# A change to a kernel

A Trainium2 kernel in raw Bass for eight cores. Each change is traced through the code before it is run; then its result is given, and at the end why.

## The inputs

From the reference program:

~~~python
D_MODEL = 1024
BATCH = 8
SEQ = 2048
DEPTH = 1
DEC_BATCH = 128
DEC_SEQ = 4
PAST_LEN = 16384
PAGE_SIZE = 128
N_META = 16
POOL_WINDOWS = (2, 4, 8, 16)
N_POOL_GROUPS = len(POOL_WINDOWS)
POOL_W = D_MODEL // 2
POOL_GC = POOL_W // N_POOL_GROUPS
POOL_BUF = max(POOL_WINDOWS) - 1
CONV_W = D_MODEL - POOL_W
CONV_HEADS = 4
CONV_K = 3
CONV_BUF = CONV_K - 1
MIX_W = POOL_W + CONV_W
IN_W = POOL_W + 3 * CONV_W
D_FF = 4 * D_MODEL
EPS = 1e-6
kernel_name = "hymba_pool_shortconv_decode_step"
def setup_inputs(seed: int = 0) -> dict:
    key = jax.random.key(seed)
    ks = jax.random.split(key, 16)
    f32 = jnp.float32
    n = lambda k, s, sc: jax.random.normal(k, s, f32) * sc
    return {
        "x_prompt": n(ks[0], (BATCH, SEQ, D_MODEL), 1.0),
        "x_sample": n(ks[1], (DEC_BATCH, DEC_SEQ, D_MODEL), 1.0),
        "state_pool": n(ks[2], (DEPTH, DEC_BATCH, POOL_BUF, POOL_W), 1.0),
        "state_conv": n(ks[3], (DEPTH, DEC_BATCH, CONV_BUF, CONV_W), 1.0),
        "meta_tokens": n(ks[4], (N_META, D_MODEL), 1.0),
        "norm1_g": 1.0 + n(ks[5], (DEPTH, D_MODEL), 0.05),
        "w_in": n(ks[6], (DEPTH, D_MODEL, IN_W), D_MODEL ** -0.5),
        "pool_w": n(ks[7], (DEPTH, N_POOL_GROUPS, POOL_GC, POOL_GC), POOL_GC ** -0.5),
        "pool_scale": 1.0 + n(ks[8], (DEPTH, POOL_W), 0.1),
        "conv_w": n(ks[9], (DEPTH, CONV_K, CONV_W), CONV_K ** -0.5),
        "w_out": n(ks[10], (DEPTH, MIX_W, D_MODEL), MIX_W ** -0.5),
        "norm2_g": 1.0 + n(ks[11], (DEPTH, D_MODEL), 0.05),
        "w1": n(ks[12], (DEPTH, D_MODEL, D_FF), D_MODEL ** -0.5),
        "w2": n(ks[13], (DEPTH, D_FF, D_MODEL), D_FF ** -0.5),
        "final_g": 1.0 + n(ks[14], (D_MODEL,), 0.05),
    }
~~~

## The kernel

This version passes the check below. Parts that the changes do not touch are left out, as marked.

~~~python
import contextlib
import numpy as np
import concourse.bass as bass
import concourse.mybir as mybir
from concourse.bass_utils import run_bass_kernel_spmd
F32 = mybir.dt.float32
BF16 = mybir.dt.bfloat16
U8 = mybir.dt.uint8
ALU = mybir.AluOpType
AF = mybir.ActivationFunctionType
N_CORES = 8
D = 1024
# ... lines 13 to 20 left out
NG = len(PROMPT_COLS)
LAST = NG - 1
SKIP = tuple(NMETA if g == 0 else 0 for g in range(NG))
CSKIP = tuple(NMETA - 2 if g == 0 else 0 for g in range(NG))
SCOLS = tuple(NS if g == LAST else 0 for g in range(NG))
M_OUT = tuple(PROMPT_COLS[g] + SCOLS[g] for g in range(NG))
N_IN = tuple(SKIP[g] + M_OUT[g] for g in range(NG))
NB = max(N_IN)
H = 16
# ... lines 30 to 32 left out
TM = M_OUT[LAST] // 2
UP7 = tuple(range(2, 19))
DOWN7 = (1, 2, 3, 4, 6, 7, 8, 9, 11, 12, 13, 14, 16, 17)
# ... lines 36 to 41 left out
    def wait_ge(self, sem, count):
        if count > self.passed.get(id(sem), 0):
            self.queue.wait_ge(sem, count)
            self.passed[id(sem)] = count
def build_nc():
# ... lines 47 to 61 left out
    yg = [dout("y%d" % g, [4, 128, 2, M_OUT[g]] if g < LAST else [2, 2, 128, 4, TM]) for g in range(NG)]
# ... lines 63 to 98 left out
    WS = carve(4 * 4, F32)
# ... lines 100 to 114 left out
    carve(4 * M_OUT[LAST] * 4, F32)
    CV0 = carve(2 * NB * 4, F32, "p (t n) -> p t n", t=2, at=CV_OFF)
    CV1 = carve(2 * NB * 4, F32, "p (t n) -> p t n", t=2, at=UBS_OFF)
    CVL = carve(4 * M_OUT[LAST] * 4, F32, "p (t n) -> p t n", t=4, at=CV_OFF)
# ... lines 119 to 145 left out
    ASUM_OFF, XSUM_OFF, RT_OFF = CV_OFF, CV_OFF + 3 * HALF, CV_OFF + 6 * HALF
    RT = [carve(NB * 4, F32, at=RT_OFF + j * NB * 4) for j in range(4)]
# ... lines 148 to 156 left out
    TSQ = carve(2 * M_OUT[LAST] * 4, F32, "p (t n) -> p t n", t=2, at=RT_OFF)
# ... lines 158 to 164 left out
    def cvbuf(g, p):
        return CVL[:, 2 * p:2 * p + 2, :] if g == LAST else (CV0, CV1)[p]
# ... lines 167 to 174 left out
    def sums_at(off, g):
        h = M_OUT[g] // 2
        return [carve(4 * h * 2, BF16, "p (k n) -> p k n", k=4, at=off + j * 4 * h * 2) for j in range(4 if g == LAST else 3)]
    def xsums(i):
        t = sums_at(XSUM_OFF, i % NG)
        return {1: t[0], 2: t[1], 4: t[2], 3: t[3] if i % NG == LAST else xhalves(i % NG)[0][1]}
# ... lines 181 to 205 left out
    for i in range(NSTEP - 3):
        ROUND += [("D", i, u) for u in range(2)] if i in DOWN7 else [("d", i, p) for p in DORDER[i]]
# ... lines 208 to 212 left out
    for kind, g, p in ROUND:
        unit = (kind, g, p)
        if kind in "UD":
# ... lines 216 to 218 left out
            for first, q in BANKS[unit].items():
                BEFORE[unit + (first,)] = [held[q]] if q in held else []
                held[q] = unit + (first,)
# ... lines 222 to 233 left out
    def bank(kind, i, u, first):
        return psall[:, 512 * BANKS[kind, i, u][first]:512 * BANKS[kind, i, u][first] + M_OUT[i % NG]]
    def ups(i):
        return 2 * sum(j < i for j in UP7)
    def downs(i):
        return 2 * sum(j < i for j in DOWN7)
# ... lines 240 to 263 left out
    with contextlib.ExitStack() as st:
# ... lines 265 to 309 left out
        def lifted(n, q):
            return raised, 4 * (n - 1) + (11, 12, 22, 21).index(q) + 1
# ... lines 312 to 319 left out
        def emptied(kind, g, p, first=0):
            if kind == "U":
                n = ups(g) + p + 1
                return lifted(n, 21) if first == 1 else built(n, 12 if first == 5 else 11)
            if kind == "D":
                return added(downs(g) + p + 1, {1: 4, 5: 3, 2: 2}[first])
            if kind == "u":
                return (u_out_v, p + 1) if g == 0 else (u_taken, p + 1) if g == 1 else (u_out_a, 2 * (g - 2) + p + 1) if g < LAST else (us_out, p + 1)
            if kind == "c":
                return (c_out_v, 2 * g + p + 1) if g < 2 else (c_out_a, 2 * (g - 2) + p + 1) if g < LAST else (cs_out, p + 1)
# ... lines 330 to 348 left out
        def _(queue):
# ... lines 350 to 373 left out
            L = H + PROMPT_COLS[LAST]
# ... lines 375 to 390 left out
            for j in range(2):
                e.wait_ge(t_scaled, j + 1)
                queue.dma_start(out=yg[LAST][0, j], in_=OUT[0][:, 4 * j:4 * j + 4, :]).then_inc(y_out, 16)
            e.wait_ge(t_scaled, 3)
            queue.dma_start(out=yg[LAST][1, 0], in_=OUT[1][:, 0:4, :]).then_inc(y_out, 16)
# ... lines 396 to 401 left out
        def _(queue):
# ... lines 403 to 481 left out
            def mixed_chunk(g, k):
                if k == 0:
                    e.wait_ge(pool0_done, g + 1)
                    if g == LAST:
                        e.wait_ge(spool, 1)
                elif k < 4:
                    e.wait_ge(pool_done, 3 * g + k)
                    if g == LAST:
# ... lines 490 to 527 left out
            def product(kind, i, u, j, first, w, x, done):
                h, out = M_OUT[i % NG] // 2, bank(kind, i, u, first)
                for t in range(2):
                    for k in range(4):
                        ins = queue.matmul(out=out[:, t * h:(t + 1) * h], lhsT=rows(w, k)[:, t * 128:(t + 1) * 128], rhs=x[:, k, 0:h],
                                           start=(j == first and t + k == 0), stop=(t == 1 and k == 3), skip_group_check=True)
# ... lines 534 to 619 left out
            def tail_up(half, p):
                lo, h = half * TM, p // 2
                ps = claim("f", NSTEP - 1 + half, p)
                for t in range(2):
                    f = 2 * (p % 2) + t
                    for k in range(8):
                        ins = queue.matmul(out=ps[:, t, 0:TM], lhsT=W1H[1][h][:, k, f * 128:(f + 1) * 128], rhs=H2[LAST][:, k, lo:lo + TM],
# ... lines 627 to 719 left out
            for i in range(NSTEP - 3):
                if i in DOWN7:
# ... lines 722 to 816 left out
        def free_a2(e, i, p):
# ... lines 818 to 827 left out
            else:
                before = min(i, NSTEP - 1) - 2
                if before in DOWN7:
# ... lines 831 to 836 left out
        def _(queue):
# ... lines 838 to 909 left out
            def scan(g, c):
# ... lines 911 to 914 left out
                if g == 0:
                    e.wait_ge(scan0_done, c)
                    first = s[:, H - 1:H]
                else:
                    e.wait_ge(ws_kept, i - 2)
                    if g < LAST or c == 1:
                        e.wait_ge(ws_kept, i - 1)
                    e.wait_ge(pool_done, i - 1)
                    first = WS[:, c:c + 1]
                if g == LAST and c > 1:
                    e.wait_ge(spool, SPOOL[c])
                queue.tensor_tensor_scan(out=s[:, H:L], data0=u[:, H:L], data1=u[:, H - w:L - w], initial=first, op0=ALU.add, op1=ALU.subtract).then_inc(scan_done, 1)
# ... lines 927 to 933 left out
            def spool0():
# ... lines 935 to 937 left out
                queue.tensor_tensor(out=MD[0][:, 0, PROMPT_COLS[LAST]:M_OUT[LAST]], in0=UBS[:, 0, 224:288], in1=UBS[:, 0, 240:304], op=ALU.subtract).then_inc(spool, 1)
            def spool_end(c):
                levels = c + 1
                e.wait_ge(spool, SPOOL[c] + levels + 1)
                queue.tensor_tensor(out=MD[0][:, c, PROMPT_COLS[LAST]:M_OUT[LAST]], in0=PT[(levels - 1) % 2][:, 240:304], in1=PT[levels % 2][:, 240:304],
# ... lines 943 to 948 left out
            def conv_stap(c, j):
                n = PROMPT_COLS[LAST]
# ... lines 951 to 953 left out
            def y_out_pair(g, p):
                c0, n = 2 * p, M_OUT[g]
                e.wait_ge(b_full, 2 * g + p + 1)
                for c in (c0, c0 + 1):
                    e.wait_ge(tap[c], taps(g + 1))
                    if g == LAST:
# ... lines 960 to 986 left out
                e.wait_ge(spool, 16)
                e.wait_ge(pool_done, 15)
                e.wait_ge(y_done, 10)
                for done in (npp_out, nps_out, ncp_out, ncs_out):
                    e.wait_ge(done, 16)
            def weight_sum(dst, w, s1, s2, j):
                (a11, a12), (a21, a22) = w
                p, q, op = {1: (a21, a22, ALU.add), 2: (s1, a11, ALU.subtract), 4: (a12, s2, ALU.subtract), 3: (a11, a21, ALU.subtract)}[j]
                return queue.tensor_tensor(out=dst, in0=p, in1=q, op=op)
            def sum_w1(b, u, j):
                for h in range(2):
                    e.wait_ge(w1_in[b % 2][h], 16 * (b // 2 + 1))
                if b == 0:
                    region_free(e)
                if j == 3:
                    e.wait_ge(*w1_ready(b, u, 1))
                    if b == 0:
                        e.wait_ge(f_full, 8)
                    elif b == NBLK - 1:
                        e.wait_ge(up_last_full, ups(NG * b))
                else:
                    if b:
                        e.wait_ge(up_last_full, ups(NG * b - 1) + u + 1)
                    if j > 1:
                        e.wait_ge(*w1_ready(b, u, j // 2))
                weight_sum(w1s(b, u, j)[0], w1q(b, u), WS1[u][1], WS1[u][2], j).then_inc(w1_diff if j == 3 else w1_sum, 1)
            def sum_w2(b, u, j):
                e.wait_ge(w2_in[u], 16 * (b + 1))
                e.wait_ge(w2_in[2 + u], 16 * (b + 1))
                if j == 3:
                    e.wait_ge(*w2_ready(b, u, 1))
                    if b < NBLK - 1:
                        e.wait_ge(d_full, plain(NG * b) + DORDER[NG * b].index(2 + u) + 1)
                    else:
                        e.wait_ge(up_last_full, ups(NG * b))
                else:
                    if b:
                        e.wait_ge(down_last_full, downs(NG * b - 1) + u + 1)
                    else:
                        region_free(e)
                        for v in range(4):
                            e.wait_ge(*squared(1, v))
                    if j > 1:
                        e.wait_ge(*w2_ready(b, u, j // 2))
                pieces = w2s(b, u, j)
                if len(pieces) == 1:
                    weight_sum(pieces[0], w2q(u), WS2[u][1], WS2[u][2], j).then_inc(w2_diff if j == 3 else w2_sum, 1)
                else:
                    (a11, a12), (a21, a22) = w2q(u)
                    for k in range(2):
                        ins = queue.tensor_tensor(out=pieces[k], in0=a12[:, 2 * k:2 * k + 2, :], in1=WS2[u][2][:, 2 * k:2 * k + 2, :], op=ALU.subtract)
                    ins.then_inc(w2_sum, 1)
            def column_sum(x, t, j):
                (b11, b12), (b21, b22) = x
                p, q, op = {3: (b22, b12, ALU.subtract), 2: (t[3], b11, ALU.add), 1: (b22, t[2], ALU.subtract), 4: (b21, t[2], ALU.subtract)}[j]
                return queue.tensor_tensor(out=t[j], in0=p, in1=q, op=op)
            def sum_x(i, j):
                g = i % NG
                e.wait_ge(applied, 8 * (3 + g) + 8)
                if j != 3 or g == LAST:
                    e.wait_ge(stat_full, 10)
                    if ups(i):
                        e.wait_ge(up_last_full, ups(i))
                elif g < 2:
                    e.wait_ge(f_full, 4 * g + 4)
                if j == 2:
                    e.wait_ge(*x_ready(i, 3))
                elif j != 3:
                    e.wait_ge(*x_ready(i, 2))
                column_sum(xhalves(g), xsums(i), j).then_inc(x_diff if j == 3 else x_sum, 1)
            def sum_a(i, j):
                for p in range(4):
                    hidden(e, i, p)
                n = downs(i) // 2
                if j == 3:
                    e.wait_ge(y_done, 10)
                else:
                    e.wait_ge(stat_full, 10)
                    if n:
                        e.wait_ge(down_last_full, 2 * n)
                    e.wait_ge(*a_ready(i, 3 if j == 2 else 2))
                column_sum(ahalves(i), asums(i), j).then_inc(a_sum, 1)
            def kept(u, first):
                return RT[{1: (0, 3), 5: (1, 0), 6: (2, 1)}[first][u]]
            def make(i, u, q):
                n, m = ups(i) + u, M_OUT[i % NG]
                j, first, part = {11: (2, 2, 1), 12: (3, 5, 6), 22: (7, 1, 5)}[q]
                t = kept(u, part)[:, 0:m]
                e.wait_ge(*upped(n + 1, j))
                e.wait_ge(*took(n + 1, part))
                queue.tensor_tensor(out=t, in0=bank("U", i, u, first), in1=t, op=ALU.add).then_inc(made, 1)
            def add_down(i, u, j):
                g, h, n = i % NG, M_OUT[i % NG] // 2, downs(i) + u
                first, k, c = {1: (1, 0, 0), 5: (5, 1, 1), 6: (1, 0, 1), 2: (2, 0, 0), 3: (5, 0, 1), 7: (1, 1, 1), 4: (1, 1, 0)}[j]
                x = xcols(g, 4 * k + 2 * u, 4 * k + 2 * u + 2)[:, :, c * h:(c + 1) * h]
                e.wait_ge(*downed(n + 1, j))
                if j in (2, 3, 7):
                    e.wait_ge(*added(n + 1, {2: 1, 3: 6, 7: 5}[j]))
                queue.tensor_tensor(out=x, in0=bank("D", i, u, first).rearrange("p (t n) -> p t n", t=2), in1=x, op=ALU.add).then_inc(down_last_added if j == 4 else down_added, 1)
            def square(i, p, m, lo, n):
                e.wait_ge(relu_done, relus(i) + p + 1)
                free_a2(e, i, p)
                r = rbuf(i, p)[:, :, 0:n]
                queue.tensor_tensor(out=A2[m][:, 2 * p:2 * p + 2, lo:lo + n], in0=r, in1=r, op=ALU.mult).then_inc(squared_v, 1)
            def tail_add(half, p):
                i = 4 * half + p
                x = X[LAST][:, 2 * p:2 * p + 2, half * TM:half * TM + TM]
                e.wait_ge(t_full, i + 1)
                queue.tensor_tensor(out=x, in0=tail_pair(p)[:, :, 0:TM], in1=x, op=ALU.add).then_inc(t_added, 1)
            def tail_scale(half, j):
                y = OUT[half][:, 4 * j:4 * j + 4, :]
                e.wait_ge(t_rs, half + 1)
                e.wait_ge(t_gain_a, 8 + 4 if half else 4 * j + 4)
                if half and j:
                    e.wait_ge(t_gain_p, 4)
                queue.tensor_tensor(out=y, in0=y, in1=PSP[2][:, half, 0:TM].unsqueeze(1).to_broadcast([128, 4, TM]), op=ALU.mult).then_inc(t_scaled, 1)
            queue.memset(ONES, 1.0 / D).then_inc(ones_set, 1)
            queue.memset(ONES32, 1.0 / D).then_inc(ones32_set, 1)
            queue.memset(ZERO, 0.0).then_inc(zero_set, 1)
            e.wait_ge(cst_in, 16)
            for c in range(4):
                queue.tensor_scalar(out=PSC[:, c:c + 1], in0=psc[:, c:c + 1], scalar1=1.0 / POOL_WIN[c], scalar2=None, op0=ALU.mult).then_inc(psc_set, 1)
            for j in range(4):
                gain(0, 2 * j)
                gain(0, 2 * j + 1)
                halves(0, j, j + 1)
            cast_win0(1)
            cast_win0(2)
            cast_win0(5)
            cast_win0(7)
            gain(1, 1)
            u_out(0)
            u_out(1)
            gain(1, 4)
            scan0(1)
            scan0(2)
            gain(1, 6)
            gain(1, 7)
            add_square(1, 6, 4)
            add_square(2, 7, 5)
            halves(1, 0, 7, 6)
            add_half(0, 7)
            add_half(1, 8)
            scan(0, 1)
            c_out(0, 0)
            pool(0, 1)
            scan(0, 2)
            scale_u(0)
            scale_u(1)
            scan0(3)
            pool(0, 2)
            scan(0, 3)
            c_out(0, 1)
            pool(0, 3)
            z_out(0, 0)
            z_out(0, 1)
            conv_tap(0, 0, 1)
            conv_tap(0, 0, 2)
            c_out(1, 0)
            conv_tap(0, 2, 1)
            conv_tap(0, 3, 1)
            conv_tap(0, 1, 1)
            conv_tap(0, 2, 2)
            conv_tap(0, 1, 2)
            conv_tap(0, 3, 2)
            conv_rms(e, queue, 0, 1)
            c_out(1, 1)
# ... lines 1154 to 1338 left out
            square(1, 1, 1, 0, M_OUT[1])
            for j in (1, 2, 4):
                sum_w1(0, 1, j)
            def down_first(i):
                add_down(i, 0, 1)
                add_down(i, 0, 5)
                b = i // NG
                add_down(i, 0, 6)
                if i in (1, 2, 7, 12):
                    sum_x(i + 2, 3)
                if i == 17:
                    apply(10, 4)
                else:
                    sum_x(i + 2, 2)
                add_down(i, 0, 2)
                add_down(i, 0, 3)
                if i % NG == 3:
                    sum_w1(b + 1, 0, 4)
                if i == 17:
                    apply(10, 5)
                add_down(i, 0, 7)
                add_down(i, 1, 1)
                add_down(i, 1, 5)
                add_down(i, 0, 4)
                add_down(i, 1, 6)
                if i == 17:
                    apply(10, 6)
                else:
                    sum_x(i + 2, 1)
                add_down(i, 1, 2)
                add_down(i, 1, 3)
                if i % NG == 3:
                    sum_w1(b + 1, 0, 3)
                add_down(i, 1, 7)
            for i in range(NSTEP - 3):
                b, last = i // NG, i % NG == LAST
                if i == 0:
                    sum_w1(0, 0, 3)
                    sum_w1(0, 1, 3)
                    add_mlp(0, 0)
                    for k in range(3):
                        apply(9, k)
                    sum_x(2, 3)
                    sum_x(2, 2)
                    add_mlp(0, 2)
                    for k in range(3, 6):
                        apply(9, k)
                    sum_x(2, 1)
                    add_mlp(0, 1)
                    apply(9, 6)
                    apply(9, 7)
                    sum_w2(0, 0, 1)
                    sum_x(2, 4)
                    add_mlp(0, 3)
                    sum_w2(0, 0, 2)
                    sum_w2(0, 0, 4)
                    sum_w2(0, 0, 3)
                elif i in DOWN8:
                    add_mlp(i, 0)
                    sum_x(i + 2, 2)
                    sum_x(i + 2, 1)
                    sum_w2(b, 0, 1)
                    add_mlp(i, 2)
                    sum_w2(b, 0, 2)
                    sum_w2(b, 0, 4)
                    sum_w2(b, 0, 3)
                    sum_x(i + 2, 4)
                    add_mlp(i, 1)
                    sum_w2(b, 1, 1)
                    sum_w2(b, 1, 2)
                    sum_w2(b, 1, 4)
                    add_mlp(i, 3)
                    sum_w2(b, 1, 3)
                else:
                    down_first(i)
                    if i % NG == 3:
                        sum_w1(b + 1, 1, 1)
                    sum_x(i + 2, 4)
                    add_down(i, 1, 4)
                if i + 1 in DOWN7:
                    sum_a(i + 1, 3)
                make(i + 2, 0, 11)
                make(i + 2, 0, 12)
                if i + 1 in DOWN7:
                    sum_a(i + 1, 2)
                make(i + 2, 0, 22)
                if i in (2, 3):
                    sum_x(i + 3, 3)
                if i % NG == 3:
                    sum_w1(b + 1, 1, 2)
                    sum_w1(b + 1, 1, 4)
                    sum_w1(b + 1, 1, 3)
                if i == 0:
                    for j in (1, 2, 4, 3):
                        sum_w2(0, 1, j)
                if i + 1 in DOWN7:
                    sum_a(i + 1, 1)
                    sum_a(i + 1, 4)
                if i == 16:
                    for k in range(4):
                        apply(10, k)
                if i > 14:
                    fold_sum(e, queue, i - 5)
                if i % NG == 2 and b < NBLK - 1:
                    sum_w1(b + 1, 0, 1)
                make(i + 2, 1, 11)
                make(i + 2, 1, 12)
                if i > 14:
                    low_part(e, queue, i - 5)
                make(i + 2, 1, 22)
                if i % NG == 2 and b < NBLK - 1:
                    sum_w1(b + 1, 0, 2)
            down_first(17)
            apply(10, 7)
            add_down(17, 1, 4)
            add_mlp(18, 0)
            for k in range(3):
                apply(11, k)
            add_mlp(18, 1)
            apply(11, 3)
            apply(11, 4)
            fold_sum(e, queue, 12)
            apply(11, 5)
            low_part(e, queue, 12)
            add_mlp(18, 2)
            apply(11, 6)
            add_squares(e, queue, 13, 1)
            apply(11, 7)
            add_mlp(18, 3)
            apply(12, 0)
            apply(12, 1)
            add_squares(e, queue, 13, 2)
            square(19, 0, 1, 0, TM)
            add_squares(e, queue, 13, 3)
            for k in range(2, 5):
                apply(12, k)
            square(20, 0, 1, TM, TM)
            low_part(e, queue, 13)
            for k in range(5, 8):
                apply(12, k)
            for p in range(4):
                tail_add(0, p)
                apply(13, p)
            tail_add(1, 0)
            apply(13, 4)
            tail_add(1, 1)
            apply(13, 5)
            apply(13, 6)
            tail_add(1, 2)
            apply(13, 7)
            tail_add(1, 3)
            tail_scale(0, 0)
            tail_scale(0, 1)
            tail_scale(1, 0)
            tail_scale(1, 1)
        @block.scalar
        def _(queue):
            e = Engine(queue)
            def gain(g, k):
                e.wait_ge(cst_in, 16)
                e.wait_ge(x_in[g][k // 2], 16)
                queue.activation(out=H2[g][:, k:k + 1, :], in_=X[g][:, k:k + 1, :], func=AF.Copy, scale=g1T[:, k:k + 1]).then_inc(gained_a, 1)
            def square_piece(g, j):
                e.wait_ge(x_in[g][j], 16)
                if g:
                    e.wait_ge(stat_full, 1)
                queue.activation(out=SQ4[j][:, :, 0:N_IN[g]], in_=X[g][:, 2 * j:2 * j + 2, :], func=AF.Square).then_inc(first_sq, 1)
            def cast_win0(k):
                e.wait_ge(win0_in[k // 2], 16)
# ... lines 1508 to 1549 left out
                queue.copy(out=U1[:, 2 * p:2 * p + 2, H:H + N_IN[1]], in_=PSP[pair("u", 1, p)][:, :, 0:N_IN[1]]).then_inc(u_taken, 1)
            def u_halo_copy(g, p):
                c0, L = 2 * p, H + PROMPT_COLS[g]
                e.wait_ge(*(u_out_v, 2 * g + p + 1) if g < 2 else (u_out_a, 2 * (g - 2) + p + 1))
                if g:
                    r = 0 if g == 1 else g
                    e.wait_ge(pool_done, 3 * r + 2 * p + 1)
                    if p == 0:
                        e.wait_ge(pool0_done, r + 1)
                queue.copy(out=ubuf(g + 1)[:, c0:c0 + 2, 0:H], in_=ubuf(g)[:, c0:c0 + 2, L - H:L]).then_inc(u_halo, 1)
            def keep_ws(g, c):
                L, i = H + PROMPT_COLS[g], 3 * g + c - 1
                e.wait_ge(scan_done, i + 1)
                queue.copy(out=WS[:, c:c + 1], in_=PT[i % 2][:, L - 1:L]).then_inc(ws_kept, 1)
            def tap0(g, c):
                p, n = c // 2, PROMPT_COLS[g]
                e.wait_ge(z_done, 2 * g + p + 1)
                if g == 0:
                    e.wait_ge(stat_full, 2)
                else:
                    e.wait_ge(z_halo[c], g)
                    e.wait_ge(y_done, 7 if g == LAST else 2 * (g - 1) + p + 1)
                queue.activation(out=cvbuf(g, p)[:, c % 2, 0:n], in_=ZB[:, c, H - 2:H - 2 + n], func=AF.Copy, scale=cw[:, 0, c:c + 1]).then_inc(tap[c], 1)
            def stap0(c):
                n = PROMPT_COLS[LAST]
                e.wait_ge(z_done, 9 + c // 2)
                e.wait_ge(sc_in, 16)
                queue.activation(out=CVL[:, c, n:n + NS], in_=ZBS[:, c, 0:NS], func=AF.Copy, scale=cw[:, 0, c:c + 1]).then_inc(stap[c], 1)
            def z_halo_copy(g, c):
                L = H + PROMPT_COLS[g]
                e.wait_ge(tap[c], taps(g) + 3)
                queue.copy(out=ZB[:, c, H - 2:H], in_=ZB[:, c, L - 2:L]).then_inc(z_halo[c], 1)
            def u_out(g, p):
                c0, n = 2 * p, PROMPT_COLS[g]
                ps = PSP[pair("u", g, p)]
                e.wait_ge(u_full, 2 * g + p + 1)
                r = 0 if g == 2 else g - 1
                e.wait_ge(pool_done, 3 * r + 2 * p + 1)
                if p == 0:
                    e.wait_ge(pool0_done, r + 1)
                e.wait_ge(u_halo, 2 * (g - 1) + p + 1)
                queue.copy(out=UB[:, c0:c0 + 2, H:H + n], in_=ps[:, :, 0:n]).then_inc(u_out_a, 1)
                if SCOLS[g]:
                    e.wait_ge(y_done, 8)
                    queue.copy(out=UBS[:, c0:c0 + 2, 240:304], in_=ps[:, :, n:n + NS]).then_inc(us_out, 1)
            def c_out(g, p):
                c0, n = 2 * p, PROMPT_COLS[g]
                ps = PSP[pair("c", g, p)]
                e.wait_ge(c_full, 2 * g + p + 1)
                e.wait_ge(z_halo[c0], g)
                e.wait_ge(z_halo[c0 + 1], g)
                queue.copy(out=ZB[:, c0:c0 + 2, H:H + n], in_=ps[:, :, 0:n]).then_inc(c_out_a, 1)
                if SCOLS[g]:
                    queue.copy(out=ZBS[:, c0:c0 + 2, 32:96], in_=ps[:, :, n:n + NS]).then_inc(cs_out, 1)
            def scale_pool_w(q):
                e.wait_ge(pwf_in, 16)
                e.wait_ge(psc_set, 4)
                queue.activation(out=PWS[:, q, :], in_=PWF[:, q, :], func=AF.Copy, scale=PSC[:, q:q + 1]).then_inc(pws_set, 1)
            def fold_out(q):
                e.wait_ge(fold_full, q + 1)
                queue.copy(out=WOUT[:, q, :].rearrange("p (t n) -> p t n", t=2), in_=PSP[3]).then_inc(wout_folded, 1)
            def spool_less(c):
                levels = c + 1
                e.wait_ge(spool, SPOOL[c] + levels)
                queue.activation(out=PT[levels % 2][:, 240:304], in_=UBS[:, c, 240:304], func=AF.Copy, scale=-float(POOL_WIN[c])).then_inc(spool, 1)
            def relu(i, p, n):
                e.wait_ge(f_full, firsts(i) + p + 1)
                if i == 0:
                    e.wait_ge(o_full, 16)
                if p > 1 or i in (1, NSTEP):
                    e.wait_ge(*squared(i if p > 1 else i - 1, p - 2 if p > 1 else p + 2))
                if i == NSTEP - 1 and p == 0:
                    e.wait_ge(up_last_full, ups(15))
                queue.activation(out=rbuf(i, p)[:, :, 0:n], in_=PSP[pair("f", i, p)][:, :, 0:n], func=AF.Relu).then_inc(relu_done, 1)
            def square(i, p, m, lo, n):
                e.wait_ge(relu_done, relus(i) + p + 1)
                free_a2(e, i, p)
                queue.activation(out=A2[m][:, 2 * p:2 * p + 2, lo:lo + n], in_=rbuf(i, p)[:, :, 0:n], func=AF.Square).then_inc(squared_a, 1)
            def relu_square(i, p):
                n = M_OUT[i % NG]
                relu(i, p, n)
                square(i, p, i % 2, 0, n)
            def kept(u, first):
                return RT[{1: (0, 3), 5: (1, 0), 6: (2, 1)}[first][u]]
            def take(i, u, j):
                n, m = ups(i) + u, M_OUT[i % NG]
                e.wait_ge(*upped(n + 1, j))
                if n == 0:
                    e.wait_ge(stat_full, 10)
                    e.wait_ge(rs_done, 12)
                if u and j > 1:
                    e.wait_ge(*lifted(n, {5: 11, 6: 22}[j]))
                elif n > 1:
                    e.wait_ge(*(lifted(n - 1, 11 if u else 12) if u or j == 6 else lifted(n, {1: 22, 5: 12}[j])))
                queue.copy(out=kept(u, j)[:, 0:m], in_=bank("U", i, u, 5 if j == 5 else 1)).then_inc(taken, 1)
            def rectify(i, u, q):
                n, m = ups(i) + u, M_OUT[i % NG]
                if q == 21:
                    e.wait_ge(up_last_full, n + 1)
                    y = bank("U", i, u, 1)
                else:
                    e.wait_ge(*built(n + 1, q))
                    y = kept(u, {11: 1, 12: 6, 22: 5}[q])[:, 0:m]
                queue.activation(out=y, in_=y, func=AF.Relu).then_inc(rectified, 1)
            def raise_(i, u, q):
                n, m = ups(i) + u, M_OUT[i % NG]
                h = m // 2
                y = bank("U", i, u, 1) if q == 21 else kept(u, {11: 1, 12: 6, 22: 5}[q])[:, 0:m]
                f, c = divmod(q - 11, 10)
                e.wait_ge(rectified, 4 * n + (11, 12, 22, 21).index(q) + 1)
                free_a2(e, i, 0)
# ... lines 1661 to 1666 stand in the diff
                if v:
                    sq(v, 3)
                rectify(i, 0, 11)
                raise_(i, 0, 11)
                rectify(i, 0, 12)
                take(i, 1, 1)
                raise_(i, 0, 12)
                take(i, 1, 5)
                rectify(i, 0, 22)
                raise_(i, 0, 22)
                take(i, 1, 6)
                if v:
                    high(v)
                rectify(i, 0, 21)
                raise_(i, 0, 21)
                for q in (11, 12, 22, 21):
                    rectify(i, 1, q)
                    raise_(i, 1, q)
            def tail_square(half, p):
                i = 4 * half + p
                e.wait_ge(t_added, i + 1)
                if half == 0 and p == 0:
                    e.wait_ge(raised, 4 * ups(19))
                if half == 0 and p in (1, 2):
                    e.wait_ge(sum_chain, chain(13) + 3)
                if p == 3:
                    e.wait_ge(t_sum, (1, 4)[half])
                queue.activation(out=tail_squares(half, p), in_=X[LAST][:, 2 * p:2 * p + 2, half * TM:half * TM + TM], func=AF.Square).then_inc(t_sq, 1)
            def tail_gain(half, k):
                e.wait_ge(t_added, 4 * half + k // 2 + 1)
                queue.activation(out=OUT[half][:, k:k + 1, :], in_=X[LAST][:, k:k + 1, half * TM:half * TM + TM], func=AF.Copy, scale=fgT[:, k:k + 1]).then_inc(t_gain_a, 1)
            def tail_log(half):
                e.wait_ge(stat_full, 15 + half)
                e.wait_ge(*(t_rs, 1) if half else (rs_done, 16))
                queue.activation(out=RS[:, 0:TM], in_=PSP[2][:, half, 0:TM], func=AF.Ln, bias=EPS).then_inc(t_ln, 1)
            def tail_rms(half):
                e.wait_ge(t_ln, half + 1)
                queue.activation(out=PSP[2][:, half, 0:TM], in_=RS[:, 0:TM], func=AF.Exp, scale=-0.5).then_inc(t_rs, 1)
            queue.dma_start(out=CST, in_=cst_d).then_inc(cst_in, 16)
            e.wait_ge(ones32_set, 1)
            queue.activation(out=RS[:, 0:8], in_=ONES32[:, 0:8], func=AF.Ln, bias=EPS).then_inc(ln_done, 1)
            for j in range(4):
                square_piece(0, j)
            cast_win0(0)
            e.wait_ge(ln_done, 1)
            log_rms(0)
            cast_win0(3)
            first_rms(0, 1)
            cast_win0(4)
            cast_win0(6)
            first_rms(0, 2)
            gain(1, 0)
            square_piece(1, 0)
            gain(1, 2)
            gain(1, 3)
            square_piece(1, 1)
            gain(1, 5)
            square_piece(1, 2)
            square_piece(1, 3)
            take_u(0)
            take_u(1)
            u_halo_copy(0, 0)
            u_halo_copy(0, 1)
            keep_ws(0, 1)
            log_rms(1)
            first_rms(1, 1)
            first_rms(1, 2)
            keep_ws(0, 2)
            u_halo_copy(1, 0)
            keep_ws(0, 3)
            u_halo_copy(1, 1)
            tap0(0, 0)
            for q in range(4):
                scale_pool_w(q)
            tap0(0, 2)
            tap0(0, 3)
            z_halo_copy(0, 0)
            tap0(0, 1)
            z_halo_copy(0, 2)
            z_halo_copy(0, 1)
# ... lines 1747 to 1922 left out
            queue.dma_start(out=yg[LAST][1, 1], in_=OUT[1][:, 4:8, :]).then_inc(y_out, 16)
        @block.gpsimd
        def _(queue):
# ... lines 1926 to 1952 left out
            def tail_gain(k):
                e.wait_ge(t_added, 4 + k // 2 + 1)
                queue.tensor_scalar(out=OUT[1][:, k:k + 1, :], in0=X[LAST][:, k:k + 1, TM:2 * TM], scalar1=fgT[:, k:k + 1], scalar2=None, op0=ALU.mult).then_inc(t_gain_p, 1)
# ... lines 1956 to 2054 left out
~~~

## The check

Each version is built for the chip and then run in the instruction-level simulator with its race detector on. The run must end, and the outputs must be finite and agree with the reference within bounds. A version can fail by a data race, a semaphore race, a deadlock, NaN or inf, wrong values, a read of memory that it has not written, or a refusal by the build. The simulator fills memory that was never written with NaN and refuses most reads of bytes that still belong to an earlier tile.

## Change 1, to the kernel above

~~~diff
--- before.py
+++ after.py
@@ -1661,6 +1661,25 @@
                 out = A2[i % 2][:, 4 * f + 2 * u:4 * f + 2 * u + 2, c * h:(c + 1) * h]
                 queue.activation(out=out, in_=y.rearrange("p (c n) -> p c n", c=2), func=AF.Square).then_inc(raised, 1)
             def up_units(i, v=None):
+                if i % NG == LAST:
+                    take(i, 0, 1)
+                    take(i, 0, 5)
+                    take(i, 0, 6)
+                    rectify(i, 0, 11)
+                    raise_(i, 0, 11)
+                    take(i, 1, 1)
+                    rectify(i, 0, 12)
+                    take(i, 1, 5)
+                    raise_(i, 0, 12)
+                    rectify(i, 0, 22)
+                    take(i, 1, 6)
+                    raise_(i, 0, 22)
+                    rectify(i, 0, 21)
+                    raise_(i, 0, 21)
+                    for q in (11, 12, 22, 21):
+                        rectify(i, 1, q)
+                        raise_(i, 1, q)
+                    return
                 take(i, 0, 1)
                 take(i, 0, 5)
                 take(i, 0, 6)
~~~

### Trace

1. The diff has one hunk, in the scalar queue's `up_units(i, v=None)`. For `i % NG == LAST` it adds an early branch that ends in `return`. The branch issues the same `take`, `rectify` and `raise_` calls in a different interleaving, and it leaves out `sq(v, 3)` and `high(v)`. It touches the RT buffers through `kept`, the "U" banks, A2, and the semaphores `taken`, `rectified` and `raised`. No buffer, shape or bank number is new.

2. Which steps take the branch? Group count: `e.wait_ge(pool_done, 15)` with three pools per group and `e.wait_ge(y_done, 10)` with two per group give NG = 5, so LAST = 4. `UP7 = tuple(range(2, 19))` holds 4, 9 and 14, so these steps are the ones affected. For step 4, `ups(4)` = 2 × 2 = 4, since only 2 and 3 lie below 4 in UP7. For step 9 it is 14, and for step 14 it is 24.

3. Is `sq(v, 3)` or `high(v)` lost? The call sites of `up_units` are left out, so whether any of steps 4, 9, 14 is given a `v` is not shown. The printed vector code calls `fold_sum(e, queue, i - 5)` only for i > 14, which suggests that a `v` goes with later steps. The point cannot be settled on the printed lines and nothing is rested on it.

4. Do the increment orders change? In the old order `taken` goes (0,1), (0,5), (0,6), (1,1), (1,5), (1,6); the new order is the same. `raised` goes 11, 12, 22, 21 for u = 0 and then for u = 1, as `lifted` assumes with `(11, 12, 22, 21).index(q) + 1`. `rectified` goes in the same order. The counts therefore still name the same instructions, and only the place of each `take` relative to `rectify` and `raise_` has moved.

5. Old interleaving after `raise_(i, 0, 11)`: rectify 12, take (1,1), raise 12, take (1,5), rectify 22, raise 22, take (1,6), rectify 21. New: take (1,1), rectify 12, take (1,5), raise 12, rectify 22, take (1,6), raise 22, rectify 21. So `take(i, 1, 1)` and `take(i, 1, 5)` moved up by one call each, and `take(i, 1, 6)` moved ahead of `raise_(i, 0, 22)`.

6. `take(i, 1, 1)` at i = 4: n = ups(4) + 1 = 5. With u = 1 and j = 1 the first condition `u and j > 1` is false; `elif n > 1` gives `lifted(n - 1, 11)` = `lifted(4, 11)` = (raised, 4·3 + 0 + 1) = 13. The destination is `kept(1, 1)` = RT[3], last used by unit 3's part 1. Before step 4, four units have been raised, so `raised` reaches 16 from earlier calls on this queue. The wait is met, and RT[3] is not used by unit 4 at all. This moved call closes.

7. `take(i, 1, 5)` at i = 4: `lifted(5, 11)` = 4·4 + 0 + 1 = 17. The destination is `kept(1, 5)` = RT[0], which holds unit 4's part 1, read last by `raise_(4, 0, 11)`. That raise is issued earlier in the new branch and brings `raised` to 17. The wait is satisfiable and guards the overwrite of RT[0].

8. `take(i, 1, 6)` at i = 4: the line is `e.wait_ge(*lifted(n, {5: 11, 6: 22}[j]))`, so `lifted(5, 22)` = (raised, 4·4 + index 2 + 1) = 19. The destination is `kept(1, 6)` = RT[1], and RT[1] is `kept(0, 5)`, the buffer that unit 4's 22 is rectified into and squared from. What brings `raised` to 19? The printed `raise_` ends in `.then_inc(raised, 1)`. After four earlier units the value is 16; `raise_(4, 0, 11)` makes 17, `raise_(4, 0, 12)` makes 18, and `raise_(4, 0, 22)` makes 19. In the new branch that last raise stands directly after `take(i, 1, 6)` on the same scalar queue.

9. Could the wait be dropped by the `Engine` cache? `wait_ge` emits only `if count > self.passed.get(id(sem), 0)`. The highest `raised` count this queue waited for before is 17, from step 7, and earlier steps ask for less: `lifted` for units up to 4 gives at most 16. So 19 is emitted as a real wait.

10. Can another engine raise the semaphore to 19? In the printed code `raised` is incremented by the scalar `raise_` only, and the count formula of four per unit, all issued by that helper, leaves no room for another source. Can the queue run past the wait? The Trainium skill's page on PSUM states that the ScalarE queue is strict FIFO, so the later `raise_(4, 0, 22)` cannot start while the take ahead of it waits. The instruction that must deliver 19 is therefore behind the one that waits for 19.

11. Repeat at i = 9: n = 15, wait 4·14 + 3 = 59, with `raised` at 56 + 2 = 58. At i = 14: n = 25, wait 99, with 98 reached. The same self-wait stands on each visit, but step 4 meets it first.

12. Is a fault met earlier than this? Before the take (1,6) of step 4 the changed queue holds only takes, rectifies and raises whose waits close as in steps 6 and 7. `rectify(4, 0, 22)` needs `built(5, 22)`, fed by the vector queue's `make(4, 0, 22)`, which waits for part 5 of the unit taken before; `take(i, 0, 5)` precedes it. Nothing reads unwritten bytes and no bank changes hands.

13. Weighing: the possible loss of the `v` calls is unsettled and would come later if at all. The wait of `take(i, 1, 6)` on `raised` ≥ 19 ahead of its own producer in one in-order queue is certain on every schedule. The forecast is that scalar stops at step 4, the other engines then run out of work that does not depend on it, and the check reports a deadlock.

Verdict before the run: it deadlocks (chance of passing: 2 in 100).

### Result

The version deadlocked.

~~~text
DeadlockException: Deadlock detected!
simulate(): machine quiescent with 5 timeline(s) still parked — deadlock:
  Core 0: ACT waits for an instruction of its own.
  Core 0: ACT is stuck at I-8448 (EventSemaphore, just before kernel.py:1644): raised (Sem189) is 18 and must be >= 19. ACT I-8451 (Activation, kernel.py:1662) would add 1, but comes 3 instructions after this wait, on the same engine; 117 more instructions would add to it.
  Core 0: PL is stuck at I-9382 (EventSemaphore, just before kernel.py:1959): up_last_full (Sem181) is 5 and must be >= 6. PE I-2276 (Matmult, kernel.py:532) would add 1, but comes 34 instructions after I-2242, where PE is stuck; 28 more instructions would add to it.
  Core 0: DVE is stuck at I-6923 (EventSemaphore, just before kernel.py:1077): taken (Sem186) is 17 and must be >= 18. ACT I-8449 (TensorCopy, kernel.py:1644) would add 1, but comes 1 instruction after I-8448, where ACT is stuck; 84 more instructions would add to it.
  Core 0: SP is stuck at I-85 (EventSemaphore, just before kernel.py:385): applied (Sem223) is 64 and must be >= 66. DVE I-7771 (TensorScalarPtr, kernel.py:984) would add 1, but comes 848 instructions after I-6923, where DVE is stuck; 31 more instructions would add to it.
  Core 0: PE is stuck at I-2242 (EventSemaphore, just before kernel.py:532): taken (Sem186) is 17 and must be >= 18. ACT I-8449 (TensorCopy, kernel.py:1644) would add 1, but comes 1 instruction after I-8448, where ACT is stuck; 84 more instructions would add to it.
~~~

## Trying a fix

Step 8 found it: the message's ACT wait, raised 18 against 19, is lifted(5, 22) in take(4, 1, 6), and the increment three instructions later is raise_(4, 0, 22). DVE and PE lack that take, as taken 17 against 18. The raise must precede the take.

~~~diff
--- before.py
+++ after.py
@@ -1673,6 +1673,6 @@
                     raise_(i, 0, 12)
                     rectify(i, 0, 22)
+                    raise_(i, 0, 22)
                     take(i, 1, 6)
-                    raise_(i, 0, 22)
                     rectify(i, 0, 21)
                     raise_(i, 0, 21)
~~~

raise_(i, 0, 22) now brings raised to 19, 59 and 99 before the take that needs it and before RT[1] is overwritten. The two earlier takes stay moved; taken at 17 shows that both passed at step 4. No count or space changes. The remaining risk is a call at step 4, 9 or 14 that passes v, since the branch drops sq(v, 3) and high(v); the printed fold_sum calls make that unlikely. Chance of passing: 90 in 100.

The patched version passed the check.

The pass confirms that the order of `take(i, 1, 6)` and `raise_(i, 0, 22)` was the whole fault in the check; the patched version was not run on a chip. The swap cures it by putting the producer ahead of the wait. It gives up the early place of that one take, while the other two stay moved. Giving `kept(1, 6)` a buffer freed sooner, with matching waits, could keep all three. The try's remark on `v` rested on left-out calls.

## Why change 1 failed

A wait for a count can never pass when the count cannot be reached without an increment that stands behind the wait in the same in-order queue. The counts come from the code, and the Trainium skill's PSUM page calls ScalarE's queue strict FIFO.

The wait was a true one: `kept(1, 6)` and `kept(0, 5)` are the same buffer, RT[1], read until `raise_(i, 0, 22)`. Before the change that raise stood ahead of the take.

A chip would hang too (not run).

The trace in hindsight. Step 8 decided it, and step 10 put the producer behind the wait in one queue. Recounted, these hold: `ups` 4, 14 and 24; waits 13, 17, 19, 59 and 99.

Step 9 rested partly on left-out lines, since the body of `free_a2` is not printed; the message shows the wait was emitted. Step 10's claim that only `raise_` feeds `raised` fits the message: 34 units of 4 make 136, and 18 + 1 + 117 is 136.

Step 3's doubt about `sq` and `high` is not settled by the deadlock. The patched version keeps the early `return` and passes, so the omission does not fail the check.

To carry over. When a change moves a wait earlier within one engine's queue, or an increment later, compute the count that the wait needs and check that it can be reached without any increment that the same queue issues after the wait.
